# A change to a kernel

A Trainium2 kernel in raw Bass. Each change is traced through the code before it is run; then its result is given, and at the end why.

## The inputs

From the reference program:

~~~python
D_MODEL = 1024
BATCH = 1
SEQ = 512
DEPTH = 2
HEAD_DIM = 64
N_HEADS = D_MODEL // HEAD_DIM
BRANCH_WIDTH = N_HEADS * HEAD_DIM
N_MIXERS = 2
DILATED_PAIRS = ((128, 1), (512, 4), (2048, 16))
N_DIL_GROUPS = len(DILATED_PAIRS)
T5_BUCKETS = 32
T5_MAX_DISTANCE = 1024
GRID_W = 64
NA_ROWS = 8
NA_COLS = 16
NA_COL_BLOCK = 16
NA_SLAB = NA_COL_BLOCK + NA_COLS
RMS_EPS = 1e-6
NEG_INF = -1e30
N_A_LAYERS = (DEPTH + N_MIXERS - 1) // N_MIXERS
N_B_LAYERS = DEPTH // N_MIXERS
A_IN_COLS = N_DIL_GROUPS * 3 * BRANCH_WIDTH + BRANCH_WIDTH
B_IN_COLS = 4 * BRANCH_WIDTH
DEPTH_2 = 1
RWKV_HEADS = 8
RWKV_HEAD_DIM = 64
RWKV_WIDTH = RWKV_HEADS * RWKV_HEAD_DIM
DECAY_LORA = 64
ICLR_LORA = 64
GN_EPS = 64e-5
ATT_HEADS = 8
ATT_HEAD_DIM = 64
ATT_WIDTH = ATT_HEADS * ATT_HEAD_DIM
KV_LATENT = 128
IDX_HEADS = 8
IDX_HEAD_DIM = 64
TOPK_MAX = 256
Q_BLOCK = 128
NUM_BUCKETS = 32
MAX_DISTANCE = 128
NORM_EPS = 1e-6
N_SHIFT = 3 * RWKV_WIDTH + DECAY_LORA + ICLR_LORA
def setup_inputs(seed=0):
    out = dict(first_inputs(seed))
    for name, value in second_inputs(seed + 1).items():
        if name != "x":
            out[name + "_2"] = value
    return out
def setup_inputs(seed=0):
    import zlib
    import numpy as np
    out = dict(_drawn_inputs(seed))
    spreads = {}
    factors = {'norm_gain': 8.0,
     'a_q_gain': 8.0,
     'a_k_gain': 8.0,
     't5_bias': 8.0,
     'b_q_gain': 8.0,
     'b_k_gain': 8.0,
     'b_rpb': 7.016,
     'ada_b_2': 5.012,
     'norm_g_2': 4.584,
     'w2_2': 7.31,
     'a0_2': 2.811,
     'k_k_2': 49.984,
     'k_a_2': 4.95,
     'lnx_g_2': 64.0,
     'lnx_b_2': 200.0,
     'kv_norm_g_2': 24.944,
     'w_uk_2': 3.067,
     'rel_bias_2': 42.914,
     'w0_2': 3.783}
    for name, (base, spread) in spreads.items():
        noise = np.random.default_rng([zlib.crc32(name.encode()), seed]).standard_normal(out[name].shape)
        drawn = base * np.exp(spread * noise) if base else spread * noise
        out[name] = __import__('jax').numpy.asarray(drawn.astype(out[name].dtype))
    for name, factor in factors.items():
        out[name] = (out[name] * factor).astype(out[name].dtype)
    return out
~~~

## The kernel

This version passes the check below. Parts that the changes do not touch are left out, as marked.

~~~python
from contextlib import ExitStack
import numpy as np
import concourse.bass as bass
from concourse import mybir
F32 = mybir.dt.float32
F32R = mybir.dt.float32r
ALU = mybir.AluOpType
ACT = mybir.ActivationFunctionType
P = 128
SEQ = 512
D = 1024
KT = D // P
HEADS = 16
HD = 64
PAIRS = HEADS // 2
EPS = 1e-6
MODS = 3 * KT
ADA_SLOTS = 3
# ... lines 19 to 34 left out
CH = 64
LINE = 16
NCH = SEQ // CH
# ... lines 38 to 47 left out
    for blk, k0, n in ((0, -HD, 256), (1, HD, 256), (3, 5 * HD, 256)):
# ... lines 49 to 68 left out
        at = 0
# ... lines 70 to 74 left out
        half, exact = T5_BUCKETS // 2, T5_BUCKETS // 4
# ... lines 76 to 107 left out
    T.held = []
    nc.all_engine_barrier()
def col(tile, k):
    return tile[:, k:k + 1]
def stage_in(nc, T, I, next_src):
    with ExitStack() as ctx:
        sb = lambda n, s: ctx.enter_context(nc.sbuf_tensor(n, s, F32))
# ... lines 115 to 136 left out
        A, B, C, TREL = range(4)
# ... lines 138 to 141 left out
        with nc.Block() as block:
# ... lines 143 to 175 left out
            def _(pe):
                def turn(k):
                    if k >= 4:
                        pe.wait_ge(s_kept, k - 3)
                    if k % 2 == 0:
                        pe.wait_ge(s_x[k // 2], 16)
                    for c in range(4):
                        mm = nc.tensor.transpose(ps_t[:, k % 4, c * P:(c + 1) * P],
                                                 xin[:, c, k * P:(k + 1) * P], T.ident)
                    mm.then_inc(s_turn, 1)
# ... lines 186 to 211 left out
            def _(act):
# ... lines 213 to 224 left out
                for g, w in ((0, A_NEAR), (1, REL), (2, REL), (3, 512)):
                    at = slice(32 * g, 32 * g + 32)
# ... lines 227 to 258 left out
        nc.tensor.matmul(out, T.pair_ones_r, T.pair_ones_r, start=True, stop=True)
# ... lines 260 to 280 left out
def attention_layer(nc, T, I, L):
    G = L.groups
    NQK = 2 * G
    GATE = NQK
    UNITS = NQK + 1 + (2 if L.turn_v else 4)
    NR = NQK + (2 if L.turn_v else 1)
    VB = 0 if L.turn_v else G
    RAW = L.raw
    SLOTS = 8
    EARLY = 2
    ROWS = 4
    STEPS = PAIRS * ROWS
    VW = G * P
# ... lines 294 to 296 left out
    X, Y, HH, HL = L.x, L.y, T.HH, T.HL
# ... lines 298 to 315 left out
    T.slot0 = (slot0 + N_RING) % RING
# ... lines 317 to 339 left out
    def block_src(b):
        if b[0] == "next":
            return L.next_src(b[1])
        if b[0] == "v":
            c0 = L.w_cols(NR + b[2], b[1])
            return w_in[:, :, c0:c0 + P]
        p, i = divmod(b[1], NR)
# ... lines 347 to 350 left out
    with ExitStack() as ctx:
        sb = lambda n, s: ctx.enter_context(nc.sbuf_tensor(f"{name}_{n}", s, F32))
        pb = lambda n, s: ctx.enter_context(nc.psum_tensor(f"{name}_{n}", s, F32))
# ... lines 354 to 359 left out
        qk = sb("qk", [P, 2, NQK, SEQ])
        vt = sb("v", [P, 2, 4, VW])
        gate = sb("gate", [P, 2, SEQ])
        sq = sb("sq", [P, 2, SEQ])
        sqh, sql = rb("sq_high", [P, SEQ]), rb("sq_low", [P, SEQ])
# ... lines 365 to 383 stand in the diff
            ada_w = sb("ada_w", [P, ADA_SLOTS, D])
            ada_sum = sb("ada_sum", [P, 3, D])
            s_as = sem("ada_summed")
            cvec, cact, adab = sb("cvec", [P, KT]), sb("cact", [P, KT]), sb("adab", [P, MODS])
            ps_mod = pb("mod", [P, 512])
            s_cin, s_ce, s_c, s_mod = sem("c_in"), sem("c_exp"), sem("c_step"), sem("mod")
            s_ada = [sem(f"ada{i}") for i in range(ADA_SLOTS)]
        ps_proj = pb("proj", [P, 2, 512])
# ... lines 392 to 397 stand in the diff
        head_in_scores = max(n for n in range(UNITS) if bank_of(n) >= 2) + 1
        s_small = sem("gains_in")
        s_w = [sem(f"w{i}") for i in range(RAW)]
        s_wh, s_wl = sem("w_high"), sem("w_low")
        s_hh, s_yh = sem("h_high"), sem("y_high")
        s_yl = sem("y_low")
        s_bias = [sem(f"bias{i}") for i in range(L.bias_heads)]
# ... lines 405 to 412 left out
        s_Sh = sem("shared_bank_half")
        s_S, s_l1, s_l2 = sem("scores_ready"), sem("peak_a"), sem("logits_ready")
        s_exp = sem("probs_ready")
        s_Ta, s_Tb, s_pa, s_pbk = sem("turned_a"), sem("turned_b"), sem("pt_a"), sem("pt_b")
        s_O, s_rc, s_pn = sem("o_ready"), sem("inv_ready"), sem("probs_normal")
        s_y = sem("y_kept")
        s_op, s_xn = sem("out_proj"), sem("x_new")
        in_slot = [[u for u in range(UNITS) if L.at[u] == s] for s in range(SLOTS)]
# ... lines 421 to 440 left out
        def _(pe):
# ... lines 442 to 448 left out
            def project(p, u):
# ... lines 450 to 464 left out
                elif L.turn_v:
                    pe.wait_ge(s_pf, UNITS * p + NQK + 2)
                    for half, k0 in ((0, SEQ - HD), (1, 0)):
                        nc.tensor.matmul(out[half * HD:(half + 1) * HD, 0:P], vfm[:, k0:k0 + HD], T.ident, start=True, stop=True)
                    for c in range(1, 4):
                        mm = nc.tensor.transpose(out[:, c * P:(c + 1) * P], vfm[:, c * P - HD:c * P + HD], T.ident)
# ... lines 471 to 479 left out
                mm.then_inc(s_proj, 1)
            def scores(t):
# ... lines 482 to 515 stand in the diff
                        mm.then_inc(s_Tb, 1)
            def apply_v(t):
# ... lines 518 to 532 stand in the diff
                b = ("ring", NR * PAIRS + m)
                i = slot_of(b)
# ... lines 535 to 546 left out
            def early_out(k):
                for m in range(EARLY):
                    out_product(m, k)
            def modulate(n):
                if n == 0:
                    pe.wait_ge(s_as, MODS)
                mm = nc.tensor.matmul(ps_mod[:, n:n + 1], ada_sum[:, n // KT, n % KT * P:(n % KT + 1) * P],
                                      T.ones[:, 0:1], start=True, stop=True)
                if n == MODS - 1:
                    mm.then_inc(s_mod, 1)
            slots = [slot_of(("ring", u)) for u in range(2)]
            first_two(pe, nc, [proj_bank(u) for u in range(2)], [wh[:, i] for i in slots], [wl[:, i] for i in slots],
# ... lines 559 to 604 stand in the diff
                if m >= EARLY:
                    for k in range(KT):
# ... lines 607 to 614 left out
        def _(act):
            def load_bias(head):
                act.dma_start((raw_bias if L.masked else bias)[:, head % L.bias_heads, :], L.bias_ap(head))\
                    .then_inc(s_bias[head % L.bias_heads], 16)
            def split_high(b):
# ... lines 620 to 622 left out
                nc.scalar.activation(high(slot_of(b)), raw[:, n % RAW, :, :], ACT.Copy).then_inc(s_wh, 1)
            for k in range(KT):
                act.wait_ge(s_ht, k + 1)
                nc.scalar.activation(HH[:, k, :], Y[:, k, :], ACT.Copy).then_inc(s_hh, 1)
# ... lines 627 to 631 left out
            def inv_norm(p, u):
                n = NQK * p + u
                act.wait_ge(s_ss, n + 1)
                if n:
                    act.wait_ge(s_pf, UNITS * p + u if u else UNITS * (p - 1) + NQK)
                nc.scalar.activation(rn[:, :], ps_ss[:, :], ACT.Ln, scale=1.0 / HD, bias=T.eps[:, 0:1]).then_inc(s_ln, 1)
                act.wait_ge(s_ln, n + 1)
                nc.scalar.activation(rn[:, :], rn[:, :], ACT.Exp, scale=-0.5).then_inc(s_r, 1)
            def after_projection(p, u):
                act.wait_ge(s_proj, UNITS * p + u + 1)
                if u < NQK:
# ... lines 643 to 651 left out
                    nc.scalar.activation(sqh[:, :], sq[:, u % 2, :], ACT.Copy).then_inc(s_sqh, 1)
                if u == GATE:
# ... lines 654 to 656 left out
                    nc.scalar.activation(gtmp, proj_bank(UNITS * p + u), ACT.Exp, scale=-1.0).then_inc(s_ge, 1)
                    if L.masked:
                        act.wait_ge(s_ge, p + 1)
                        nc.scalar.activation(gtmp, gtmp, ACT.Ln, bias=T.ones[:, 0:1]).then_inc(s_gl, 1)
                        act.wait_ge(s_gl, p + 1)
                        nc.scalar.activation(gtmp, gtmp, ACT.Exp, scale=-1.0).then_inc(s_gs, 1)
                for b in feed[p, u]:
                    split_high(b)
            def exps(t, h):
# ... lines 666 to 682 stand in the diff
            def act_normal(t, h):
# ... lines 684 to 702 stand in the diff
            if L.masked:
                act.wait_ge(s_cin, 32)
                nc.scalar.activation(cact[:, :], cvec[:, :], ACT.Exp, scale=-1.0).then_inc(s_ce, 1)
            for u in range(UNITS):
                if 1 <= u <= NQK:
                    inv_norm(0, u - 1)
                after_projection(0, u)
# ... lines 710 to 756 stand in the diff
                    split_high(order[first_free + m])
                act.wait_ge(s_xn, m + 1)
# ... lines 759 to 764 left out
            nc.scalar.activation(T.rn[:, :], ps_ss[:, :], ACT.Ln, scale=1.0 / D, bias=T.eps[:, 0:1]).then_inc(s_nln, 1)
            act.wait_ge(s_nln, 1)
            nc.scalar.activation(T.rn[:, :], T.rn[:, :], ACT.Exp, scale=-0.5).then_inc(s_nr, 1)
        @block.gpsimd
        def _(pool):
# ... lines 770 to 774 left out
            def mask(head):
                pool.wait_ge(s_bias[head % L.bias_heads], 16 * (head // L.bias_heads + 1))
                if head >= L.bias_heads:
                    q, h = divmod(head - L.bias_heads, 2)
                    pool.wait_ge(s_l2, SLOTS * q + SLOTS - 1 + h)
                for c0, w, r0, m0 in L.mask_plan:
# ... lines 781 to 810 left out
        def _(dve):
# ... lines 812 to 821 left out
            def take(p, u):
# ... lines 823 to 825 left out
                if u < NQK:
# ... lines 827 to 832 left out
                    else:
                        nc.vector.scalar_tensor_tensor(out=qk[:, d, u, :], in0=src, scalar=col(gains, u), in1=rn[:, :],
                                                       op0=ALU.mult, op1=ALU.mult).then_inc(s_pf, 1)
                elif u == GATE:
                    if L.masked:
                        dve.wait_ge(s_gs, p + 1)
                    else:
# ... lines 840 to 842 left out
                        nc.vector.reciprocal(gtmp, gtmp).then_inc(s_gs, 1)
                        dve.wait_ge(s_gs, 2 * p + 2)
                    nc.vector.tensor_tensor(gate[:, d, :], src, gtmp, ALU.mult).then_inc(s_pf, 1)
                elif L.turn_v:
                    dve.wait_ge(s_proj, n + 1)
                    out = vfm[:, :] if u == GATE + 1 else vt[:, d, :, :].rearrange("p c n -> p (c n)")
                    nc.vector.tensor_copy(out, src).then_inc(s_pf, 1)
                else:
                    dve.wait_ge(s_proj, n + 1)
                    nc.vector.tensor_copy(vt[:, d, u - GATE - 1, :], src[:, 0:VW]).then_inc(s_pf, 1)
            def soft_peak(t, h):
                A, p, r = 2 * t + h, t // ROWS, t % ROWS
                head = 2 * p + h
                if L.masked:
                    dve.wait_ge(s_bm, 3 * (head + 1))
# ... lines 858 to 905 stand in the diff
                dve.wait_ge(s_c, 1)
                nc.vector.reciprocal(cact[:, :], cact[:, :]).then_inc(s_c, 1)
                dve.wait_ge(s_c, 2)
# ... lines 909 to 933 stand in the diff
                if n < 3:
                    dve.wait_ge(s_c, 3)
                    nc.vector.tensor_scalar(into, rows, col(cact, 0), None, ALU.mult).then_inc(s_as, 1)
                else:
                    dve.wait_ge(s_as, n - 2)
# ... lines 939 to 968 stand in the diff
            for m in range(KT):
                dve.wait_ge(s_op, m + 1)
# ... lines 971 to 976 left out
def layer_a_space(T, I):
    L = Space()
    L.w_in, L.x, L.index = "a_w_in", T.X0, 0
    width = HEADS * HD
    L.w_cols = lambda i, p: ((i // 2 * 3 + i % 2) * width if i < 6 else 9 * width if i == 6
                             else ((i - 7) * 3 + 2) * width) + p * P
    return L
def dilated_attention(nc, T, I, L):
    NQK, GATE, V0, VT = 6, 6, 7, 12
    UNITS, NR, VB, RAW = 13, 8, 2, 3
    EARLY, ROWS = 5, 4
    STEPS = PAIRS * ROWS
    VW = 3 * P
    WIN, BIAS = 256, 6 * P
# ... lines 991 to 998 left out
    X, Y, HH, HL = T.X0, T.Y, T.HH, T.HL
# ... lines 1000 to 1031 left out
    T.slot0 = (slot0 + ring_no(N_RING)) % RING
# ... lines 1033 to 1038 left out
        elif b[1] in IN_V:
# ... lines 1040 to 1056 left out
    def block_src(b):
        if b[0] == "next":
            return L.next_src(b[1])
        if b[0] == "v":
            c0 = L.w_cols(NR + b[2], b[1])
# ... lines 1062 to 1075 left out
    with ExitStack() as ctx:
        sb = lambda n, s: ctx.enter_context(nc.sbuf_tensor(f"a_{n}", s, F32))
        pb = lambda n, s: ctx.enter_context(nc.psum_tensor(f"a_{n}", s, F32))
# ... lines 1079 to 1083 left out
        qk = sb("qk", [P, 2, NQK, SEQ])
        vt = sb("v", [P, 2, 4, VW])
        vfm = sb("v_feature_major", [P, SEQ])
        gate = sb("gate", [P, 2, SEQ])
# ... lines 1088 to 1091 left out
        bias = sb("bias", [P, 2, BIAS])
        probs = sb("probs", [P, 4, 2, 2 * WIN])
        pt = sb("pt", [P, 2, 4, P])
# ... lines 1095 to 1101 left out
        ps_s = pb("scores", [P, 2, 512])
        ps_pt = pb("turned", [P, 2, 512])
# ... lines 1104 to 1106 left out
        banks = [ps_proj[:, 0, :], ps_proj[:, 1, :], ps_s[:, 0, :], ps_s[:, 1, :], ps_pt[:, 0, :], ps_pt[:, 1, :], ps_o[:, :]]
# ... lines 1108 to 1121 left out
        s_S, s_l2, s_exp = sem("scores_ready"), sem("logits_ready"), sem("exps_ready")
        s_swap, s_chain, s_ew = sem("stats_swapped"), sem("share_step"), sem("weights_exp")
        s_pn = sem("probs_normal")
        s_Ta, s_Tb, s_pa, s_pbk = sem("turned_a"), sem("turned_b"), sem("pt_a"), sem("pt_b")
        s_O, s_y = sem("o_ready"), sem("y_kept")
# ... lines 1127 to 1162 left out
        def _(pe):
# ... lines 1164 to 1170 left out
            def project(p, u):
# ... lines 1172 to 1201 left out
            def scores(p, t):
                if t == 0:
                    pe.wait_ge(s_pf, UNITS * p + NQK if p else IN_SCORES)
                if p or t:
                    pe.wait_ge(s_l2, 2 * (4 * p + t))
                near = [(0, t * P, WIN)] if t < 3 else [(0, t * P, P), (P, 0, P)]
                for g, c0, k0, w in [(0, *n) for n in near] + [(1, WIN, t * P, P), (2, WIN + P, t * P, P)]:
                    for h in range(2):
                        hp = slice(h * HD, (h + 1) * HD)
                        mm = nc.tensor.matmul(ps_s[:, h, c0:c0 + w], qk[hp, p % 2, 2 * g, t * P:(t + 1) * P],
                                              qk[hp, p % 2, 2 * g + 1, k0:k0 + w], start=True, stop=True)
                        if g == 2:
                            mm.then_inc(s_S, 1)
            def turn(p, t):
                n = 4 * p + t
                if n == 0:
                    pe.wait_ge(s_pf, IN_TURNED)
                for h in range(2):
                    pe.wait_ge(s_pn, 4 * n + 2 * h + 2)
                    if n:
                        pe.wait_ge(s_pbk if h else s_pa, n)
                    for c in range(4):
                        mm = nc.tensor.transpose(ps_pt[:, h, c * P:(c + 1) * P], probs[:, t, h, c * P:(c + 1) * P], T.ident)
                    mm.then_inc(s_Tb if h else s_Ta, 1)
            def apply_v(p, t):
# ... lines 1227 to 1232 left out
                for c, (tile, g) in enumerate(((t, 0), ((t + 1) % 4, 0), (t, 1), (t, 2))):
                    for h in range(2):
                        o = ps_o[h * HD:(h + 1) * HD, :]
                        into = by_time(o)[:, :, 3 - t, :] if g == 0 else o[:, (3 - t) * P:(4 - t) * P]
# ... lines 1237 to 1295 left out
            def inv_norm(p, u):
                n = NQK * p + u
                act.wait_ge(s_ss, n + 1)
                if n:
                    act.wait_ge(s_pf, UNITS * p + u if u else UNITS * (p - 1) + NQK)
                nc.scalar.activation(rn[:, :], ps_ss[:, :], ACT.Ln, scale=1.0 / HD, bias=T.eps[:, 0:1]).then_inc(s_ln, 1)
                act.wait_ge(s_ln, n + 1)
                nc.scalar.activation(rn[:, :], rn[:, :], ACT.Exp, scale=-0.5).then_inc(s_r, 1)
# ... lines 1304 to 1325 left out
            def exps(p, t):
                for h in range(2):
                    act.wait_ge(s_l2, 2 * (4 * p + t) + h + 1)
                    for part in range(2):
                        e = probs[:, t, h, part * WIN:(part + 1) * WIN]
                        nc.scalar.activation(e, e, ACT.Exp, scale=-1.0, bias=stat[:, own, part, t, h, 0:1],
                                             accum_out=stat[:, own, part, t, h, 1:2]).then_inc(s_exp, 1)
# ... lines 1333 to 1335 left out
            def keep_pt(p, t):
                n = 4 * p + t
                act.wait_ge(s_Ta, n + 1)
                if n:
                    act.wait_ge(s_O, n)
                nc.scalar.activation(pt[:, 0, :, :], ps_pt[:, 0, :].rearrange("p (c n) -> p c n", n=P), ACT.Copy).then_inc(s_pa, 1)
            def y_high(k):
                act.wait_ge(s_y, k + 1)
                if k == 0:
                    act.wait_ge(s_proj, UNITS * PAIRS)
                nc.scalar.activation(HH[:, k, :], Y[:, k, :], ACT.Copy).then_inc(s_yh, 1)
# ... lines 1347 to 1431 left out
                def normal(out, x, r):
                    return nc.vector.scalar_tensor_tensor(out=out, in0=x, scalar=col(gains, u), in1=r, op0=ALU.mult, op1=ALU.mult)
# ... lines 1434 to 1505 left out
            def normal(p, t):
                for h in range(2):
                    for part in range(2):
                        e = probs[:, t, h, part * WIN:(part + 1) * WIN]
                        nc.vector.tensor_scalar(e, e, share[:, part, t, h:h + 1], None, ALU.mult).then_inc(s_pn, 1)
            def keep_pt(p, t):
                n = 4 * p + t
                dve.wait_ge(s_Tb, n + 1)
                if n:
                    dve.wait_ge(s_O, n)
                nc.vector.tensor_copy(pt[:, 1, :, :], ps_pt[:, 1, :].rearrange("p (c n) -> p c n", n=P)).then_inc(s_pbk, 1)
# ... lines 1517 to 1521 left out
            def keep_y(p):
                dve.wait_ge(s_O, 4 * (p + 1))
                nc.vector.tensor_tensor(Y[:, p, :][:, ::-1], ps_o[:, :], gate[:, p % 2, :][:, ::-1], ALU.mult).then_inc(s_y, 1)
# ... lines 1525 to 1562 left out
    L = Space()
    L.name, L.index, L.groups = "b", 1, 1
    L.w_in, L.w_out = "b_w_in", "b_w_out"
    L.x, L.y, L.x_out = T.Y, T.X0, T.X0
    L.raw, L.v_after, L.turn_v = 3, [], True
    L.score_banks, L.bank_per_head = 2, True
    width = HEADS * HD
    L.w_cols = lambda i, p: (0, 1, 3, 2)[i] * width + p * P
    L.gain_src = [(lambda g: I["b_q_gain"][0].rearrange("(d o) -> d o", o=1), 0),
                  (lambda g: I["b_k_gain"][0].rearrange("(d o) -> d o", o=1), 0)]
    L.at = [0, 2, 4, 6, 7]
    L.masked = True
    L.squares_at = [(2, 5), (3, 4)]
    L.head_banks = [0, 1, 2, 3, 0]
    L.bias_cols, L.raw_cols, L.max_cols = B_MASK, 256, 256
    L.bias_heads, L.bias_at = 4, 0
# ... lines 1579 to 1582 left out
    L.score_plan = [[(h, h, c0, 0, k0, w, c0 + w == 256) for k0, c0, w in pieces(r) for h in range(2)] for r in range(4)]
    L.bias_plan = [[((0, 1), (0, 0), 256, 0, s0)] for s0 in seg0]
    L.act_chunks = lambda h, n: 0 if h else n
    L.turn_at = lambda h, c: (h, c * P)
    L.o_at = lambda t: (t % 2, 384)
    L.chunks = [[(r, 0), ((r + 1) % 4, 0)] for r in range(4)]
    L.mask_plan = [(c0, 256, 0, c0) for c0 in (0, 256, 512)]
    L.bias_ap = lambda h: bass.AP(tensor=I["scr_b"].tensor, offset=h * 8 * B_Y * 8 + HD,
                                  ap=[[8, 16], [B_Y * 8, 8], [1, 256]])
# ... lines 1592 to 1595 left out
    L.reorder = reorder
    return L
class Ring:
    def __init__(self, nc, T, name, tile, blocks, first=PRE):
# ... lines 1600 to 1625 left out
S_PLAN = [(kind, TILE0[kind] + j, C_COLS[kind] + j * P) for kind in ("q", "wdad", "pr", "pk", "pv")
          for j in range(1 if kind == "wdad" else 4)]
def modulated_projections(nc, T, I):
    X, HH, HL = T.X0, T.HH, T.HL
    with ExitStack() as ctx:
        sb = lambda n, s: ctx.enter_context(nc.sbuf_tensor(f"m_{n}", s, F32))
        pb = lambda n, s: ctx.enter_context(nc.psum_tensor(f"m_{n}", s, F32))
# ... lines 1633 to 1645 left out
        ps_mod, ps_wi = pb("mod", [P, 512]), pb("wi", [P, 512])
# ... lines 1647 to 1659 left out
        for kind, _, c0 in M_PLAN:
# ... lines 1661 to 1668 left out
        slot = lambda u: (slot0 + u) % RING
        T.slot0 = (slot0 + NU) % RING
# ... lines 1671 to 1791 left out
def sparse_attention(nc, T, I):
    QI, KI, Q, LAT = TILE0["qi"], TILE0["ki"], TILE0["q"], TILE0["ckv"]
    AH, HP = 8, 4
    STEPS = 4 * HP
# ... lines 1796 to 1798 left out
    with ExitStack() as ctx:
        sb = lambda n, s: ctx.enter_context(nc.sbuf_tensor(f"s_{n}", s, F32))
        pb = lambda n, s: ctx.enter_context(nc.psum_tensor(f"s_{n}", s, F32))
# ... lines 1802 to 1805 left out
        kt, vt = sb("kt", [P, 4, SEQ]), sb("vt", [P, 4, 512])
# ... lines 1807 to 1809 left out
        now, before = sb("now", [P, 2, SEQ]), T.Y[:, 2:4, :]
        bm = T.Y[:, 0:2, :]
        logits, probs = sb("logits", [P, 2, SEQ]), sb("probs", [P, 2, SEQ])
        relu = [probs, logits]
        pt = [sb("pt", [P, 4, P]), T.rn[:, :].rearrange("p (c n) -> p c n", n=P)]
        top = sb("top", [P, 2, 8])
        peak, total, inv = sb("peak", [P, LINE]), sb("total", [P, LINE]), sb("inv", [P, LINE])
        mu, one_mu = sb("mu", [P, LINE]), sb("one_mu", [P, LINE])
        ps_p = pb("proj", [P, 2, 512])
        ps_s, ps_pt = pb("scores", [P, 2, 512]), pb("turned", [P, 2, 512])
# ... lines 1820 to 1824 left out
        s_S, s_l, s_exp, s_rc, s_pn, s_T, s_pt, s_O, s_y = (
            sem(n) for n in ("scores", "logits", "probs", "inv", "probs_normal", "turned", "pt", "o", "y_kept"))
# ... lines 1827 to 1833 left out
        slot = lambda u: (slot0 + u) % RING
        T.slot0 = (slot0 + NU) % RING
# ... lines 1836 to 1845 left out
        masked = lambda i: (AH + 1) * i
        half = lambda h: slice(h * HD, (h + 1) * HD)
# ... lines 1848 to 1903 left out
            def turn(t, h):
                pe.wait_ge(s_pn, 2 * t + h + 1)
                if t:
                    pe.wait_ge(s_pt, 2 * (t - 1) + h + 1)
                for c in range(t // HP + 1):
                    mm = nc.tensor.transpose(ps_pt[:, h, c * P:(c + 1) * P], probs[:, h, c * P:(c + 1) * P], T.ident)
                mm.then_inc(s_T, 1)
            def apply_v(t):
                i, j = divmod(t, HP)
                pe.wait_ge(s_pt, 2 * t + 2)
                if t >= 2:
                    pe.wait_ge(s_y, t - 1)
                for c in range(i + 1):
                    for h in range(2):
                        mm = nc.tensor.matmul(ps_o[half(h), t % 2, 0:P], vt[:, c, (2 * j + h) * HD:(2 * j + h + 1) * HD],
                                              pt[h][:, c, :], start=(c == 0), stop=(c == i))
                mm.then_inc(s_O, 1)
# ... lines 1921 to 1968 left out
            def keep_pt(t, h):
                w = t // HP + 1
                act.wait_ge(s_T, 2 * t + h + 1)
                if t:
                    act.wait_ge(s_O, t)
                nc.scalar.activation(pt[h][:, 0:w, :], ps_pt[:, h, 0:w * P].rearrange("p (c n) -> p c n", n=P),
                                     ACT.Copy).then_inc(s_pt, 1)
            def exps(t, h):
                w = (t // HP + 1) * P
                act.wait_ge(s_l, 2 * t + h + 1)
                nc.scalar.activation(probs[:, h, 0:w], logits[:, h, 0:w], ACT.Exp, scale=-1.0, bias=col(peak, h),
                                     accum_out=col(total, h)).then_inc(s_exp, 1)
# ... lines 1981 to 2104 left out
            def soft_peak(t, h):
                i, j = divmod(t, HP)
                w = (i + 1) * P
                if i == 0:
                    bias = table[:, 2 * j + h, 512 - w:512]
                else:
                    dve.wait_ge(s_bm, 2 * (t - HP) + h + 1)
                    bias = bm[:, h, 0:w]
                dve.wait_ge(s_S, 2 * t + h + 1)
                if t:
                    dve.wait_ge(s_exp, 2 * (t - 1) + h + 1)
                nc.vector.tensor_tensor_reduce(logits[:, h, 0:w], ps_s[:, h, 0:w], bias, -1.0, HUGE, ALU.add, ALU.min,
                                               col(peak, h)).then_inc(s_l, 1)
            def invert(t, h):
                dve.wait_ge(s_exp, 2 * t + h + 1)
                if t:
                    dve.wait_ge(s_pn, 2 * (t - 1) + h + 1)
                nc.vector.reciprocal(col(inv, h), col(total, h)).then_inc(s_rc, 1)
            def keep_y(t):
                i, j = divmod(t, HP)
                dve.wait_ge(s_O, t + 1)
                nc.vector.tensor_copy(T.Y[:, 4 + j, i * P:(i + 1) * P][:, ::-1], ps_o[:, t % 2, 0:P]).then_inc(s_y, 1)
# ... lines 2127 to 2156 left out
    STEPS = [("mt", "s"), ("m0", "v"), ("nt", "v"), ("pq", "v"), ("bt", "s"), ("kt", "s"), ("z1", "s"), ("vt", "s"),
             ("x1", "v"), ("y1", "v")]
# ... lines 2159 to 2170 left out
        sb = lambda n, s: ctx.enter_context(nc.sbuf_tensor(f"r_{n}", s, F32))
# ... lines 2172 to 2177 left out
        XT, nt, vt, qt, ptm, bt, kc = (sb(n, [P, 2, NCH, CH]) for n in ("xt", "nt", "vt", "qt", "pt", "bt", "kc"))
# ... lines 2179 to 2601 left out
            def keep_y(p, c):
                n = NCH * p + c
                act.wait_ge(s_ym, n + 1)
                nc.scalar.activation(T.Y[:, p, chunk(c)], ps_y[:, 0:CH], ACT.Copy).then_inc(s_yk, 1)
# ... lines 2606 to 2789 left out
    X, HH, HL, Y = T.X0, T.HH, T.HL, T.Y
# ... lines 2791 to 2793 left out
        sb = lambda n, s: ctx.enter_context(nc.sbuf_tensor(f"f_{n}", s, F32))
# ... lines 2795 to 2815 left out
        s_proj, s_exp, s_sig, s_step, s_take = sem("projected"), sem("exp"), sem("sigmoid"), sem("step"), sem("taken")
        s_y, s_m = sem("gated"), sem("merged")
# ... lines 2818 to 2868 left out
            def turn(k):
                pe.wait_ge(s_o, k + 1)
                if k >= 2:
                    pe.wait_ge(s_tok, k - 1)
                for r in range(4):
                    mm = nc.tensor.transpose(ps_t[k % 2][:, r * P:(r + 1) * P], scaled[:, k % 2, r * P:(r + 1) * P], T.ident)
                mm.then_inc(s_turn, 1)
# ... lines 2876 to 3073 left out
        sb = lambda n, s: ctx.enter_context(nc.sbuf_tensor(n, s, F32))
        T = Space()
        T.held = []
# ... lines 3077 to 3079 left out
        T.sem = sem
        T.stored = nc.alloc_semaphore(name="stored")
        T.s_kvw, T.s_tab = nc.alloc_semaphore(name="kv_weights"), nc.alloc_semaphore(name="rel_table")
        T.s_scr = nc.alloc_semaphore(name="tables_stored")
        T.s_rvec = nc.alloc_semaphore(name="rwkv_vectors")
        T.s_next_raw = nc.alloc_semaphore(name="merge_w_raw")
        T.s_wr = [nc.alloc_semaphore(name=f"sparse_w{i}") for i in range(S_RAW)]
        T.consts = sb("consts", [P, CONST_COLS["all"][1]])
        part = lambda n: T.consts[:, CONST_COLS[n][0]:CONST_COLS[n][0] + CONST_COLS[n][1]]
        T.ident, T.ones, T.pair_ones = part("ident"), part("ones"), part("pair_ones")
        T.X0, T.Y = sb("X0", [P, KT, SEQ]), sb("Y", [P, KT, SEQ])
        T.HH, T.HL = (ctx.enter_context(nc.sbuf_tensor(n, [P, KT, SEQ], F32R)) for n in ("h_high", "h_low"))
# ... lines 3092 to 3094 left out
        T.wh, T.wl = ring("w_high", RING), ring("w_low", RING)
        T.slot0 = 0
        T.pair_ones_r = ctx.enter_context(nc.sbuf_tensor("pair_ones_r", [P, P], F32R))[:, :]
        T.eps = sb("eps", [P, LINE])
        T.norm_gain = sb("norm_gain", [P, 4, KT])
        T.rn = sb("rn", [P, SEQ])
        T.mod_lines = sb("mod", [P, 2 * LINE])
        T.mod, T.wi = T.mod_lines[:, 0:MODS], sb("wi", [P, 2 * LINE])
        T.causal = part("causal")
# ... lines 3104 to 3147 left out
~~~

## The check

Each version is built for the chip and then run in the instruction-level simulator with its race detector on. The run must end, and the outputs must be finite and agree with the reference within bounds. A version can fail by a data race, a semaphore race, a deadlock, NaN or inf, wrong values, a read of memory that it has not written, or a refusal by the build. The simulator fills memory that was never written with NaN and refuses most reads of bytes that still belong to an earlier tile.

## Change 1, to the kernel above

~~~diff
--- before.py
+++ after.py
@@ -365,19 +365,19 @@
         gtmp = sq[:, 0, :]
         rn = sb("rn", [P, SEQ])
         bias = sb("bias", [P, L.bias_heads, L.bias_cols])
-        logits = sb("logits", [P, 2, max(L.max_cols, SEQ)])
-        probs = sb("probs", [P, 2, L.max_cols])
-        pt = sb("pt", [P, 2, L.max_cols // P, P])
+        logits = sb("logits", [P, 2, 2, L.max_cols])
+        probs = sb("probs", [P, 2, 2, L.max_cols])
+        pt = sb("pt", [P, 2, 2, L.max_cols // P, P])
         gains = sb("gains", [P, NQK])
         ngain = T.norm_gain[:, L.index, :]
-        peak = sb("peak", [P, 4])
-        total = sb("total", [P, 2])
-        inv = sb("inv", [P, 2])
+        peak = sb("peak", [P, 2, 4])
+        total = sb("total", [P, 2, 2])
+        inv = sb("inv", [P, 2, 2])
         if L.turn_v:
             vfm = sb("v_feature_major", [P, SEQ])
         if L.masked:
             raw_bias = sb("raw_bias", [P, L.bias_heads, L.raw_cols])
-            raw_probs = sb("raw_probs", [P, 2, L.max_cols])
+            raw_probs = sb("raw_probs", [P, 2, 2, L.max_cols])
             T.band = sb("band", [P, B_MASK])
             s_band = sem("band")
             ada = I["ada_w_2"][0].rearrange("(k p) (j n) -> p k j n", p=P, j=3)
@@ -392,6 +392,8 @@
         ps_s = pb("scores", [P, L.score_banks, 512])
         ps_pt = pb("turned", [P, 2, 512])
         ps_ss = pb("ss", [P, 512])
+        o_tile = lambda t: ps_mod[:, (2 - t % 2) * P:(3 - t % 2) * P]
+        step_tile = lambda t: ps_pt if t % 2 else ps_s
         bank_of = lambda n: L.head_banks[n] if n < UNITS else n % 2
         proj_bank = lambda n: ps_s[:, bank_of(n) - 2, :] if bank_of(n) >= 2 else ps_proj[:, bank_of(n), :]
         bank_user = lambda n: max(m for m in range(n) if bank_of(m) == bank_of(n))
@@ -482,34 +484,23 @@
                 p, r = divmod(t, ROWS)
                 if r == 0:
                     pe.wait_ge(s_pf, UNITS * p + NQK if p else head_in_scores)
-                if t:
-                    pe.wait_ge(s_l2, 2 * t)
-                shared = [n for n, piece in enumerate(L.score_plan[r]) if piece[1] == 2]
-                for n, (h, bank, c0, kt, k0, w, final) in enumerate(L.score_plan[r]):
+                if t >= 4:
+                    pe.wait_ge(s_pa, t - 3)
+                    pe.wait_ge(s_pbk, t - 3)
+                for h, bank, c0, kt, k0, w, final in L.score_plan[r]:
                     hp = slice(h * HD, (h + 1) * HD)
-                    if shared and n == shared[2]:
-                        pe.wait_ge(s_Sh, t + 1)
-                    mm = nc.tensor.matmul(ps_s[:, bank, c0:c0 + w], qk[hp, p % 2, 2 * kt, r * P:(r + 1) * P],
+                    mm = nc.tensor.matmul(step_tile(t)[:, bank, c0:c0 + w], qk[hp, p % 2, 2 * kt, r * P:(r + 1) * P],
                                           qk[hp, p % 2, 2 * kt + 1, k0:k0 + w], start=True, stop=True)
                     if final:
                         mm.then_inc(s_S, 1)
-                    if shared and n == shared[1]:
-                        mm.then_inc(s_Sh, 1)
             def turn(t, h):
                 A, r = 2 * t + h, t % ROWS
                 pe.wait_ge(s_pn, A + 1)
                 n = len(L.chunks[r])
-                if t:
-                    pe.wait_ge(s_y, t)
-                if L.bank_per_head:
-                    if t:
-                        pe.wait_ge(s_pbk if h else s_pa, t)
-                elif A:
-                    pe.wait_ge(s_pa, A)
-                    pe.wait_ge(s_pbk, A)
+                if t + 2 < STEPS:
+                    pe.wait_ge(s_l2, 2 * (t + 2) + h + 1)
                 for c in range(n):
-                    bank, c0 = L.turn_at(h, c)
-                    mm = nc.tensor.transpose(ps_pt[:, bank, c0:c0 + P], probs[:, h, c * P:(c + 1) * P], T.ident)
+                    mm = nc.tensor.transpose(step_tile(t)[:, h, c * P:(c + 1) * P], probs[:, t % 2, h, c * P:(c + 1) * P], T.ident)
                     if c == L.act_chunks(h, n) - 1:
                         mm.then_inc(s_Ta, 1)
                     elif c == n - 1:
@@ -518,15 +509,15 @@
                 p, r = divmod(t, ROWS)
                 if r == 0:
                     pe.wait_ge(s_pf, UNITS * (p + 1))
-                kept = t + 1 if L.bank_per_head else 2 * t + 2
-                pe.wait_ge(s_pa, kept)
-                pe.wait_ge(s_pbk, kept)
-                bank, c0 = L.o_at(t)
+                pe.wait_ge(s_pa, t + 1)
+                pe.wait_ge(s_pbk, t + 1)
+                if t >= 2:
+                    pe.wait_ge(s_y, t // 2)
                 ch = L.chunks[r]
                 for c, (vtile, vg) in enumerate(ch):
                     for h in range(2):
-                        mm = nc.tensor.matmul(ps_pt[h * HD:(h + 1) * HD, bank, c0:c0 + P],
-                                              vt[:, p % 2, vtile, vg * P + h * HD:vg * P + (h + 1) * HD], pt[:, h, c, :],
+                        mm = nc.tensor.matmul(o_tile(t)[h * HD:(h + 1) * HD, :],
+                                              vt[:, p % 2, vtile, vg * P + h * HD:vg * P + (h + 1) * HD], pt[:, t % 2, h, c, :],
                                               start=(c == 0), stop=(c == len(ch) - 1))
                 mm.then_inc(s_O, 1)
             def out_product(m, k):
@@ -559,46 +550,35 @@
                       T, s_hh, s_low, s_proj)
             for u in range(2, UNITS):
                 project(0, u)
-            def a_steps():
-                for t in range(STEPS + 1):
+            def b_steps():
+                for t in range(0, STEPS + 2, 2):
                     p, r = divmod(t, ROWS)
                     if t < STEPS:
                         scores(t)
-                    for half in range(2):
-                        slot = 2 * r + half
-                        if t:
-                            turn(t - 1, half)
-                        if p < PAIRS - 1:
-                            for u in in_slot[slot]:
-                                project(p + 1, u)
-                        elif t < STEPS and slot >= 2:
-                            early_out(slot - 2)
-                    if t:
-                        apply_v(t - 1)
-            def b_steps():
-                for t in range(STEPS + 1):
-                    p, r = divmod(t, ROWS)
-                    if t < STEPS:
-                        scores(t)
-                    if t:
-                        turn(t - 1, 0)
-                        turn(t - 1, 1)
+                        scores(t + 1)
                     if p and r == 0 and t < STEPS:
                         project(p, UNITS - 1)
                     if p < PAIRS - 1:
                         project(p + 1, r)
                     elif t < STEPS:
-                        for n in range(6 * r, 6 * r + 6):
+                        pe.wait_ge(s_y, t // 2)
+                        for n in range(6 * r, 6 * r + 12):
                             modulate(n)
-                        if r:
-                            early_out(2 * r - 2)
-                            early_out(2 * r - 1)
+                        for k in range(2 if r else 0):
+                            early_out(k)
                     if t:
+                        for back in (2, 1):
+                            turn(t - back, 0)
+                            turn(t - back, 1)
+                    if p < PAIRS - 1:
+                        project(p + 1, r + 1)
+                    elif t < STEPS and r:
+                        for k in range(2, KT - 2):
+                            early_out(k)
+                    if t:
+                        apply_v(t - 2)
                         apply_v(t - 1)
-            if L.masked:
-                b_steps()
-            else:
-                a_steps()
+            b_steps()
             for k in range(KT - 2, KT):
                 early_out(k)
             for m in range(KT):
@@ -666,17 +646,15 @@
                 A, p, r = 2 * t + h, t // ROWS, t % ROWS
                 n = P * len(L.chunks[r])
                 act.wait_ge(s_l2, A + 1)
-                if t and L.masked:
-                    act.wait_ge(s_pn, A - 1)
-                elif t:
-                    act.wait_ge(s_Tb, A - 1)
-                into = raw_probs if L.masked else probs
-                nc.scalar.activation(into[:, h, 0:n], logits[:, h, 0:n], ACT.Exp, scale=-1.0,
-                                     bias=col(peak, 2 * h + 1), accum_out=col(total, h)).then_inc(s_exp, 1)
+                if t >= 2:
+                    act.wait_ge(s_pn, A - 3)
+                e = t % 2
+                nc.scalar.activation(raw_probs[:, e, h, 0:n], logits[:, e, h, 0:n], ACT.Exp, scale=-1.0,
+                                     bias=peak[:, e, 2 * h + 1:2 * h + 2], accum_out=total[:, e, h:h + 1]).then_inc(s_exp, 1)
                 if r == L.bias_at and 2 * p + h + L.bias_heads < HEADS:
                     load_bias(2 * p + h + L.bias_heads)
             def y_high(k):
-                act.wait_ge(s_y, 4 * (k + 1))
+                act.wait_ge(s_y, 2 * (k + 1))
                 if k == 0:
                     act.wait_ge(s_proj, UNITS * PAIRS)
                 nc.scalar.activation(HH[:, k, :], Y[:, k, :], ACT.Copy).then_inc(s_yh, 1)
@@ -684,19 +662,19 @@
                 A = 2 * t + h
                 n = P * len(L.chunks[t % ROWS])
                 act.wait_ge(s_rc, A + 1)
-                if t:
-                    act.wait_ge(s_Tb if h else s_Ta, t)
-                nc.scalar.activation(probs[:, h, 0:n], raw_probs[:, h, 0:n], ACT.Copy, scale=col(inv, h)).then_inc(s_pn, 1)
+                if t >= 2:
+                    act.wait_ge(s_Tb if h else s_Ta, t - 1)
+                e = t % 2
+                nc.scalar.activation(probs[:, e, h, 0:n], raw_probs[:, e, h, 0:n], ACT.Copy, scale=inv[:, e, h:h + 1]).then_inc(s_pn, 1)
             def keep_pt(t, h):
                 A = 2 * t + h
                 n = L.act_chunks(h, len(L.chunks[t % ROWS]))
                 if n == 0:
                     return
-                bank, c0 = L.turn_at(h, 0)
-                act.wait_ge(s_Ta, t + 1 if L.bank_per_head else A + 1)
-                if t:
-                    act.wait_ge(s_O, t)
-                nc.scalar.activation(pt[:, h, 0:n, :], ps_pt[:, bank, c0:c0 + n * P].rearrange("p (c n) -> p c n", n=P),
+                act.wait_ge(s_Ta, t + 1)
+                if t >= 2:
+                    act.wait_ge(s_O, t - 1)
+                nc.scalar.activation(pt[:, t % 2, h, 0:n, :], step_tile(t)[:, h, 0:n * P].rearrange("p (c n) -> p c n", n=P),
                                      ACT.Copy).then_inc(s_pa, 1)
             def load_ada(n):
                 act.dma_start(ada_w[:, n % ADA_SLOTS, :], ada[:, n // 3, n % 3, :]).then_inc(s_ada[n % ADA_SLOTS], 16)
@@ -710,47 +688,39 @@
             if L.masked:
                 for n in range(ADA_SLOTS):
                     load_ada(n)
-            def a_steps():
-                for t in range(STEPS + 1):
+            def b_steps():
+                for t in range(0, STEPS + 2, 2):
                     p, r = divmod(t, ROWS)
-                    for half in range(2):
-                        slot = 2 * r + half
-                        if t:
-                            keep_pt(t - 1, half)
-                        if t < STEPS:
-                            exps(t, half)
-                        if p < PAIRS - 1:
-                            for u in in_slot[slot]:
-                                if 1 <= u <= NQK:
-                                    inv_norm(p + 1, u - 1)
-                                after_projection(p + 1, u)
-                        elif t < STEPS and slot < KT - 1:
-                            y_high(slot)
-            def b_steps():
-                for t in range(STEPS + 1):
-                    p, r = divmod(t, ROWS)
-                    if t:
-                        keep_pt(t - 1, 0)
                     if t < STEPS:
-                        exps(t, 0)
-                        exps(t, 1)
-                        act_normal(t, 0)
-                        act_normal(t, 1)
+                        for s in (t, t + 1):
+                            exps(s, 0)
+                            exps(s, 1)
+                    if p < PAIRS - 1 and r:
+                        inv_norm(p + 1, r - 1)
+                    if t < STEPS:
+                        for s in (t, t + 1):
+                            act_normal(s, 0)
+                            act_normal(s, 1)
                     if p < PAIRS - 1:
-                        if 1 <= r <= NQK:
-                            inv_norm(p + 1, r - 1)
                         after_projection(p + 1, r)
                     elif t < STEPS:
-                        y_high(2 * r)
-                        if r < ROWS - 1:
-                            y_high(2 * r + 1)
-                    if t and ADA_SLOTS + t - 1 < MODS:
-                        act.wait_ge(s_as, t)
-                        load_ada(ADA_SLOTS + t - 1)
-            if L.masked:
-                b_steps()
-            else:
-                a_steps()
+                        for k in range(2 * r, 2 * r + 2):
+                            y_high(k)
+                    if t:
+                        keep_pt(t - 2, 0)
+                        keep_pt(t - 1, 0)
+                    if p < PAIRS - 1:
+                        if r == 0:
+                            inv_norm(p + 1, 0)
+                        after_projection(p + 1, r + 1)
+                    elif t < STEPS:
+                        for k in range(2 * r + 2, min(2 * r + 4, KT - 1)):
+                            y_high(k)
+                    for n in (t - 1, t):
+                        if n > 0 and ADA_SLOTS + n - 1 < MODS:
+                            act.wait_ge(s_as, n)
+                            load_ada(ADA_SLOTS + n - 1)
+            b_steps()
             y_high(KT - 1)
             for m in range(KT):
                 if first_free + m < len(order):
@@ -858,48 +828,43 @@
                 else:
                     dve.wait_ge(s_bias[head % L.bias_heads], 16 * (head // L.bias_heads + 1))
                 dve.wait_ge(s_S, A + 1)
-                if A >= 2:
-                    dve.wait_ge(s_exp, A - 1)
+                if A >= 4:
+                    dve.wait_ge(s_exp, A - 3)
                 segs = L.bias_plan[r]
-                first, last = col(peak, 2 * h), col(peak, 2 * h + 1)
+                e = t % 2
+                first, last = peak[:, e, 2 * h:2 * h + 1], peak[:, e, 2 * h + 1:2 * h + 2]
                 for n, (banks, c0, w, l0, b0) in enumerate(segs):
                     final = n == len(segs) - 1
                     if n:
                         dve.wait_ge(s_l1, A + 1)
+                    at = c0[h]
                     nc.vector.tensor_tensor_reduce(
-                        logits[:, h, l0:l0 + w], ps_s[:, banks[h], c0[h]:c0[h] + w], bias[:, head % L.bias_heads, b0:b0 + w], -1.0,
+                        logits[:, e, h, l0:l0 + w], step_tile(t)[:, banks[h], at:at + w], bias[:, head % L.bias_heads, b0:b0 + w], -1.0,
                         HUGE if n == 0 else first, ALU.add, ALU.min,
                         last if final else first).then_inc(s_l2 if final else s_l1, 1)
             def invert(t, h):
                 A = 2 * t + h
                 dve.wait_ge(s_exp, A + 1)
-                if t and L.masked:
-                    dve.wait_ge(s_pn, A - 1)
-                nc.vector.reciprocal(col(inv, h), col(total, h)).then_inc(s_rc, 1)
-            def normal(t, h):
-                A = 2 * t + h
-                n = P * len(L.chunks[t % ROWS])
-                invert(t, h)
-                dve.wait_ge(s_rc, A + 1)
-                nc.vector.tensor_scalar(probs[:, h, 0:n], probs[:, h, 0:n], col(inv, h), None, ALU.mult).then_inc(s_pn, 1)
+                if t >= 2:
+                    dve.wait_ge(s_pn, A - 3)
+                e = t % 2
+                nc.vector.reciprocal(inv[:, e, h:h + 1], total[:, e, h:h + 1]).then_inc(s_rc, 1)
             def keep_pt(t, h):
                 A = 2 * t + h
                 n = len(L.chunks[t % ROWS])
                 n0 = L.act_chunks(h, n)
                 if n0 == n:
                     return
-                bank, c0 = L.turn_at(h, n0)
-                dve.wait_ge(s_Tb, t + 1 if L.bank_per_head else A + 1)
-                if t:
-                    dve.wait_ge(s_O, t)
-                nc.vector.tensor_copy(pt[:, h, n0:n, :],
-                                      ps_pt[:, bank, c0:c0 + (n - n0) * P].rearrange("p (c n) -> p c n", n=P)).then_inc(s_pbk, 1)
+                dve.wait_ge(s_Tb, t + 1)
+                if t >= 2:
+                    dve.wait_ge(s_O, t - 1)
+                nc.vector.tensor_copy(pt[:, t % 2, h, n0:n, :],
+                                      step_tile(t)[:, h, n0 * P:n * P].rearrange("p (c n) -> p c n", n=P)).then_inc(s_pbk, 1)
             def keep_y(t):
                 p, r = divmod(t, ROWS)
-                bank, c0 = L.o_at(t)
-                dve.wait_ge(s_O, t + 1)
-                nc.vector.tensor_tensor(Y[:, p, r * P:(r + 1) * P][:, ::-1], ps_pt[:, bank, c0:c0 + P],
-                                        gate[:, p % 2, r * P:(r + 1) * P][:, ::-1], ALU.mult).then_inc(s_y, 1)
+                dve.wait_ge(s_O, t + 2)
+                nc.vector.tensor_tensor(Y[:, p, r * P:(r + 2) * P][:, ::-1], ps_mod[:, P:3 * P],
+                                        gate[:, p % 2, r * P:(r + 2) * P][:, ::-1], ALU.mult).then_inc(s_y, 1)
             if L.masked:
                 dve.wait_ge(s_ce, 1)
                 nc.vector.tensor_scalar(cact[:, :], cact[:, :], 1.0, None, ALU.add).then_inc(s_c, 1)
@@ -909,25 +874,6 @@
                 nc.vector.tensor_tensor(cact[:, :], cact[:, :], cvec[:, :], ALU.mult).then_inc(s_c, 1)
             for u in range(UNITS):
                 take(0, u)
-            def a_steps():
-                for t in range(STEPS + 1):
-                    p, r = divmod(t, ROWS)
-                    if t < STEPS:
-                        soft_peak(t, 0)
-                        soft_peak(t, 1)
-                    for half in range(2):
-                        if t:
-                            keep_pt(t - 1, half)
-                        if p < PAIRS - 1:
-                            for u in in_slot[2 * r + half]:
-                                if u:
-                                    take(p + 1, u - 1)
-                        if t < STEPS:
-                            normal(t, half)
-                    if p < PAIRS - 1 and r == ROWS - 1:
-                        take(p + 1, UNITS - 1)
-                    if t:
-                        keep_y(t - 1)
             def add_ada(n):
                 dve.wait_ge(s_ada[n % ADA_SLOTS], 16 * (n // ADA_SLOTS + 1))
                 rows, into = ada_w[:, n % ADA_SLOTS, :], ada_sum[:, n % 3, :]
@@ -939,30 +885,34 @@
                     nc.vector.scalar_tensor_tensor(out=into, in0=rows, scalar=col(cact, n // 3), in1=into,
                                                    op0=ALU.mult, op1=ALU.add).then_inc(s_as, 1)
             def b_steps():
-                for t in range(STEPS + 1):
+                for t in range(0, STEPS + 2, 2):
                     p, r = divmod(t, ROWS)
                     if t < STEPS:
-                        soft_peak(t, 0)
-                        soft_peak(t, 1)
-                    if t:
-                        keep_pt(t - 1, 1)
-                    if t < STEPS:
-                        invert(t, 0)
-                        invert(t, 1)
+                        for s in (t, t + 1):
+                            soft_peak(s, 0)
+                            soft_peak(s, 1)
                     if p and r == 0 and t < STEPS:
                         take(p, UNITS - 1)
+                    if t < STEPS:
+                        for s in (t, t + 1):
+                            invert(s, 0)
+                            invert(s, 1)
                     if p < PAIRS - 1 and r:
                         take(p + 1, r - 1)
                     if t < MODS:
                         add_ada(t)
-                    if p < PAIRS - 1 and r == ROWS - 1:
-                        take(p + 1, UNITS - 2)
                     if t:
-                        keep_y(t - 1)
-            if L.masked:
-                b_steps()
-            else:
-                a_steps()
+                        keep_pt(t - 2, 1)
+                        keep_pt(t - 1, 1)
+                    if p < PAIRS - 1:
+                        take(p + 1, r)
+                    if t < MODS:
+                        add_ada(t + 1)
+                    if p < PAIRS - 1 and r:
+                        take(p + 1, r + 1)
+                    if t:
+                        keep_y(t - 2)
+            b_steps()
             if L.masked:
                 dve.wait_ge(s_mod, 1)
                 nc.vector.tensor_tensor(T.mod[:, :], ps_mod[:, 0:MODS], adab[:, :], ALU.add)
~~~

### Trace

1. The diff, hunk by hunk.
   - Buffers: `logits`, `probs`, `pt`, `raw_probs`, `peak`, `total` and `inv` gain a step-parity dimension.
   - PSUM: `o_tile(t)` is a 128-column piece of `ps_mod`. `step_tile(t)` is `ps_s` for even t and `ps_pt` for odd t.
   - PE: `scores` waits on s_pa and s_pbk from t=4. `turn` waits on s_l2 of t+2 and writes into `step_tile(t)`. `apply_v` writes `o_tile` and waits on s_y at t//2.
   - PE loop: steps of two, with moved projections, `modulate` and `early_out`, plus `pe.wait_ge(s_y, t // 2)`.
   - ACT: `exps`, `act_normal` and `keep_pt` wait two steps back. `y_high` waits for 2*(k+1). The loop is in twos.
   - DVE: `soft_peak`, `invert` and `keep_pt` are likewise changed. `keep_y` handles two steps with one increment. The loop is in twos.

2. Parity buffers. `soft_peak(t,h)` overwrites the logits of t-2 after `s_exp >= A-3`, where A-3 = 2(t-2)+h+1, exactly that reader. `exps` waits `s_pn, A - 3` before rewriting `raw_probs` and `total`; s_pn follows s_rc, so `invert` has finished with total. `act_normal` waits s_Ta or s_Tb at t-1, which means turn(t-2) is done. `keep_pt` waits `s_O, t - 1`, which means apply_v(t-2) is done. All close. The new buffers add about 2 KiB each for probs, pt and raw_probs; the total cannot be formed from the printed lines.

3. Step tiles from t=4. scores(4) overwrites `ps_s` after s_pa>=1 and s_pbk>=1, so both readers of turn(0)'s output are done. turn(0,h) waited for s_l2>=5+h, so soft_peak(2,h) had read scores(2) before the transposes replaced them. Head h keeps to bank h in `score_plan`, `bias_plan` and `turn`. The PSUM collision rule of the Trainium skill (two engines in one bank and quadrant) is respected here. With `act_chunks` giving n for h=0 and 0 for h=1, head 0 raises s_Ta and head 1 raises s_Tb once each per step. This closes.

4. Is scores(2) ordered after soft_peak(0)? For t=2 it has no wait of its own, and it rewrites `ps_s` columns 0:256. Between scores(1) and scores(2), PE runs project(1,0) and project(1,1). ACT iteration 0 runs exps(0), exps(1), the four act_normal calls and after_projection(1,0), then inv_norm(1,0) waits s_ss>=3. The squares come from after_projection(1,0) (`sqh ... then_inc(s_sqh, 1)`), after the act_normals, which need s_rc>=4 and hence all four soft_peaks. The body of `project` with the squares product is left out. The old schedule needed that product no later than project(1,1): old turn(1) waited on keep_y(0), which stood behind take(1,0) and s_r, before project(1,2) was issued. So PE passes that square wait before scores(2), and the order holds transitively.

5. Projections and takes. PE does (1,0),(1,1) at t=0, (1,2),(1,3) at t=2 and (1,4) at t=4. DVE takes (1,0) at t=0, (1,1),(1,2),(1,3) at t=2 and (1,4) at t=4, the same order. n=8, which is (1,3), uses bank 0, last used by n=6, which is (1,1). take(1,1) stands before the DVE's keep_pt, so nothing circles. ADA loads: ACT iteration 2 loads rows 3 and 4. add_ada(3) in DVE iteration 2 needs only ACT work whose inputs, turns and project(1,3), depend on earlier DVE work. This closes.

6. keep_y geometry. o_tile(even) is columns 256:384 and o_tile(odd) is 128:256. `ps_mod[:, P:3 * P]` therefore holds the odd step first. Against `Y[:, p, r*P:(r+2)*P][:, ::-1]`, PSUM columns 0..127 of that view fall on block r+1 reversed, as required. The operand is one PSUM input on DVE, which is legal.

7. Counts of s_y. The only printed increment is keep_y's `.then_inc(s_y, 1)`, one per two steps. DVE calls `keep_y(t - 2)` in iteration t:
   - iteration 2: keep_y(0), s_y = 1, after s_O>=2;
   - iteration 26: keep_y(24), s_y = 13, after s_O>=26;
   - iteration 28: keep_y(26), s_y = 14, after `dve.wait_ge(s_O, t + 2)` = 28;
   - iteration 32: keep_y(30), s_y = 16.

   `y_high(7)` waits for 2*8 = 16, which agrees with the total. In apply_v, t=2 and t=3 wait for 1, and t=26 and t=27 wait for 13. Both agree with the same count.

8. Does `pe.wait_ge(s_y, t // 2)` fit that count? It is meant to keep `modulate`, which writes ps_mod columns 0:24, away from DVE's read of the same bank. It is reached for `p < PAIRS - 1` false and t<STEPS, so first at t=28 (p=7, r=0), where it asks for s_y>=14. Before it, PE has issued apply_v up to iteration 26, that is apply_v(24) and apply_v(25), so s_O is at most 26. The apply_v(26) and apply_v(27) calls stand at the end of PE iteration 28, in `if t: apply_v(t - 2); apply_v(t - 1)`, after the wait.

9. Could the fourteenth increment come another way? It belongs to keep_y(26), which needs s_O>=28. s_O is raised only at the end of apply_v, and the two missing ones are behind the blocked PE wait. PE waits on DVE for s_y 14 while DVE's keep_y(26), which would raise it, needs s_O 28 from PE. An off-by-one recheck: t=26 has p=6, so it does not reach this wait, and the value before t=28 is 13 by step 7. The cycle is real on every schedule.

10. Remaining places. At t=30 the wait would ask for 15 when keep_y(28) likewise depends on apply_v(29) issued later, the same fault. `modulate` covers 0..11 at r=0 and 12..23 at r=2, which is complete. `early_out` covers k = 0,1, then 2..5, then 6,7; y_high(6) needs s_y 14. The pool mask wait 8q+7+h matches soft_peak(4q+3,h). The pool lines for the low part of Y are left out.

11. Ranking. The double buffering and tile sharing close, the riskiest being scores(2) over scores(0), ordered through the squares of unit (1,0). The first fault met is at PE iteration t=28: `pe.wait_ge(s_y, t // 2)` asks for 14 when at most 13 can arrive before PE itself issues apply_v(27). It is certain and independent of timing, so the forecast is a deadlock in the last pair of this layer.

Verdict before the run: it deadlocks (chance of passing: 3 in 100).

### Result

The version deadlocked.

~~~text
DeadlockException: Deadlock detected!
simulate(): machine quiescent with 18 timeline(s) still parked — deadlock:
  core 0 I-10190: parked on SemWait { wait: SyncWait { sync_type: semaphore, id: 156, ant_name: Some("b_turned_a"), wait_mode: sem_ge_imm, wait_value: Some(27), wait_reg: None }, receive_overhead_ns: 8 }
  core 0 I-10484: parked on SemWait { wait: SyncWait { sync_type: semaphore, id: 125, ant_name: Some("b_y_high"), wait_mode: sem_ge_imm, wait_value: Some(1), wait_reg: None }, receive_overhead_ns: 35 }
[cut]
~~~

## Trying a fix

Steps 8 and 9 found it. The ACT line parked on `b_turned_a` 27 is `act_normal(28, 0)`: `turn(26, 0)` stands behind PE's `pe.wait_ge(s_y, t // 2)`. `b_y_high` 1 follows from that. PE's own line is cut. The wait must ask for `keep_y(t - 4)`, count 13.

~~~diff
--- before.py
+++ after.py
@@ -562,5 +562,5 @@
                         project(p + 1, r)
                     elif t < STEPS:
-                        pe.wait_ge(s_y, t // 2)
+                        pe.wait_ge(s_y, t // 2 - 1)
                         for n in range(6 * r, 6 * r + 12):
                             modulate(n)
~~~

At t=28 and t=30 the wait asks for 13 and 14. `keep_y(24)` and `keep_y(26)` supply these from products already issued, and they are the last DVE reads of `ps_mod` before each `modulate` group. The following `apply_v` calls come later on PE, so no read can overlap. The last pair and the output product have not run yet; left-out waits for the low part of Y and for the output banks could hide a second fault. That is the main risk. Chance of passing: 82 in 100.

The patched version passed the check.

The pass confirms that counts 13 and 14 free both iterations and that the left-out waits feared in the forecast hid no second fault; the patched version was not run on a chip. The patch cures the fault: `modulate` still waits for the last read of `ps_mod` whose products are already issued. It gives up no part of the change. The same line serves t=28 and t=30, so no other place needs mending.

## Why change 1 failed

The rule comes from the code: a queue cannot wait for a count that needs its own later instruction. Before the change no such wait stood here: the products lay in `ps_pt`, so `modulate` shared no bank with `keep_y`. The same cycle of semaphore waits would hang a chip (not run); the Trainium skill's "Debugging Trainium Hangs" lists an unsatisfiable set of waits as a cause.

The trace in hindsight. Steps 7 to 9 decided it, and they hold. Step 10's repeat at t=30 is the same line, and the patched version asks for 14 there.

Step 4 rested on the left-out body of `project` for when PE passes the squares wait; the pass of the patched version, which keeps that schedule, settles the doubt for the simulator. The space total left open in step 2 is settled too, as the version was built.

To carry over. When a wait is added or a loop is regrouped so that the counts change, as here to one increment per pair of steps, work out for each iteration that reaches such a wait which increment meets it. Then check that the producer's work for that increment is not issued later on the same waiting queue.
